# A change to a kernel

A Trainium2 kernel in raw Bass. Each change is traced through the code before it is run; then its result is given, and at the end why.

## The inputs

From the reference program:

~~~python
D_MODEL = 1024
BATCH = 1
SEQ = 512
DEPTH = 1
SB_HEADS = 8
SB_HEAD_DIM = 64
SB_WIDTH = SB_HEADS * SB_HEAD_DIM
SB_BLOCK = 128
GDN_HEADS = 4
GDN_HEAD_DIM = 128
GDN_WIDTH = GDN_HEADS * GDN_HEAD_DIM
GDN_CONV = 4
GDN_CHUNK = 64
D_MIX = SB_WIDTH + GDN_WIDTH
D_IN = 3 * SB_WIDTH + 4 * GDN_WIDTH + 2 * GDN_HEADS
PEER_HEADS = 8
PEER_NKEYS = 128
PEER_EXPERTS = PEER_NKEYS * PEER_NKEYS
PEER_DKEY = 256
PEER_HALF = PEER_DKEY // 2
PEER_TOPK = 16
PEER_TOKEN_BLOCK = 128
EPS = 1e-6
kernel_name = 'hybrid_stickbreak_gdn_peer'
_drawn_inputs = setup_inputs
def setup_inputs(seed: int = 0) -> dict:
    key = jax.random.key(seed)
    ks = jax.random.split(key, 17)
    f32 = jnp.float32
    L = DEPTH
    def nrm(k, shape, scale):
        return jax.random.normal(k, shape, f32) * scale
    def gain(k, shape):
        return 1.0 + 0.02 * jax.random.normal(k, shape, f32)
    dt = jnp.exp(jax.random.uniform(ks[8], (L, GDN_HEADS), f32, math.log(1e-3), math.log(1e-1)))
    return {
        'x': jax.random.normal(ks[0], (BATCH, SEQ, D_MODEL), f32),
        'norm1_g': gain(ks[1], (L, D_MODEL)),
        'w_in': nrm(ks[2], (L, D_MODEL, D_IN), D_MODEL ** -0.5),
        'sb_q_norm_g': gain(ks[3], (L, SB_HEAD_DIM)),
        'sb_k_norm_g': gain(ks[4], (L, SB_HEAD_DIM)),
        'sb_out_norm_g': gain(ks[5], (L, SB_HEAD_DIM)),
        'gdn_conv_w': nrm(ks[6], (L, GDN_CONV, 3 * GDN_WIDTH), GDN_CONV ** -0.5),
        'gdn_a_log': jnp.log(jax.random.uniform(ks[7], (L, GDN_HEADS), f32, 1.0, 16.0)),
        'gdn_dt_bias': dt + jnp.log(-jnp.expm1(-dt)),
        'gdn_out_norm_g': gain(ks[9], (L, GDN_HEAD_DIM)),
        'w_out': nrm(ks[10], (L, D_MIX, D_MODEL), D_MIX ** -0.5),
        'norm2_g': gain(ks[11], (L, D_MODEL)),
        'peer_w_q': nrm(ks[12], (L, D_MODEL, PEER_HEADS * PEER_DKEY), D_MODEL ** -0.5),
        'peer_keys1': nrm(ks[13], (L, PEER_HEADS, PEER_NKEYS, PEER_HALF), PEER_HALF ** -0.5),
        'peer_keys2': nrm(ks[14], (L, PEER_HEADS, PEER_NKEYS, PEER_HALF), PEER_HALF ** -0.5),
        'peer_u': nrm(ks[15], (L, PEER_EXPERTS, D_MODEL), D_MODEL ** -0.5),
        'peer_v': nrm(ks[16], (L, PEER_EXPERTS, D_MODEL), PEER_TOPK ** -0.5),
    }
def setup_inputs(seed=0):
    import zlib
    import numpy as np
    out = dict(_drawn_inputs(seed))
    spreads = {}
    factors = {'sb_q_norm_g': 5.552,
     'sb_k_norm_g': 6.448,
     'sb_out_norm_g': 3.399,
     'gdn_out_norm_g': 15.256,
     'norm2_g': 13.034}
    for name, (base, spread) in spreads.items():
        noise = np.random.default_rng([zlib.crc32(name.encode()), seed]).standard_normal(out[name].shape)
        drawn = base * np.exp(spread * noise) if base else spread * noise
        out[name] = __import__('jax').numpy.asarray(drawn.astype(out[name].dtype))
    for name, factor in factors.items():
        out[name] = (out[name] * factor).astype(out[name].dtype)
    return out
~~~

## The kernel

This version passes the check below. Parts that the changes do not touch are left out, as marked.

~~~python
import math
from contextlib import ExitStack
import concourse.bass as bass
from concourse import mybir
ALU = mybir.AluOpType
ACT = mybir.ActivationFunctionType
AX = mybir.AxisListType
F32 = mybir.dt.float32
I32 = mybir.dt.int32
U32 = mybir.dt.uint32
P = 128
D = 1024
T = 512
NT = T // P
DC = D // P
SBH, SBD = 8, 64
SBW = SBH * SBD
GH, GD = 4, 128
GW = GH * GD
CONV = 4
EPS = 1e-6
COL_GQ, COL_Z = 3 * SBW, 3 * SBW + 3 * GW
COL_AB = COL_Z + GW
PH, NKEYS, HALF, TOPK = 8, 128, 128, 16
KEY_BITS = 7
NS = 2 * PH
SEL = PH * TOPK
NEG = -1.0e30
LOWEST = -3.0e38
NL = 7
KB = 256
GT = 2
NG = NT // GT
TG = GT * P
BLOCK_COL = {"gq": COL_GQ, "gk": COL_GQ + GW, "gv": COL_GQ + 2 * GW, "z": COL_Z,
             "sq": 0, "sk": SBW, "sv": 2 * SBW}
CHANNELS = ("gq", "gk", "gv")
BLOCKS = [["gk", "gq", "gv", "z", "sk", "sq", "sv"], ["sk", "sq", "sv", "gk", "gq", "gv", "z"]]
WCOLS = 256
NBLK = 2 * len(BLOCKS[0])
NUNIT = 2 * NBLK
WRING = [3, 2]
AT_ONCE = [4, 2, 1, 1]
def step_heads(t, i):
    n = AT_ONCE[t]
    return [i % 2 + 2 * (hh + n * (i // 2)) for hh in range(n)]
UH = 2
UK = UH * TOPK
NQ = P // UK
LAG = UK + 4
UNITS = NT * PH // UH
ZG, ZW = 36, 32
CHOOSE_AT, CHOOSE_EVERY = SEL - 20, 14
LINKS = 13
def link_places():
    at = {}
    first = {(i, h): (i - 1) * SEL + CHOOSE_AT + CHOOSE_EVERY * h for i in range(1, NT) for h in range(PH)}
    first.update({(0, h): 24 + CHOOSE_EVERY * (h - 3) for h in range(3, PH)})
    first[0, 2] = 9
    for choice, n in first.items():
        for link in range(LINKS):
            at.setdefault(n + link, []).append(choice + (link,))
    for link in range(LINKS):
        at.setdefault(1 + link // 2, []).append((0, 1, link))
    return at
LINK_AT = link_places()
CHOICES = [(0, 0)] + sorted({choice[:2] for links in LINK_AT.values() for choice in links})
SOFT_BEFORE = 8
WEIGH_BEFORE, WEIGH_AFTER = [UK - 4, UK - 3, UK - 2], [1, 2, 3]
PAIRS = 9 * UK
QUAD = 4
QUADS = (NT * SEL - PAIRS) // QUAD
QUAD_ROWS = 9
SINGLE = NT * SEL - QUAD
HEAD_SOFT = 6
SOFT = {UK * (k + 1) - SOFT_BEFORE: k for k in range(PAIRS // UK)}
def consumed():
    count, out = 0, {}
    for n in range(NT * SEL + LAG):
        k, j = divmod(n - LAG, UK)
        if 0 <= k < PAIRS // UK and j % NQ == NQ - 1:
            for jj in range(j - NQ + 1, j + 1):
                count += 1
                out["v", k * UK + jj] = count
        q = (n - QUAD_ROWS - PAIRS) // QUAD
        if (n - QUAD_ROWS) % QUAD == 0 and 0 <= q < QUADS:
            for j in range(QUAD):
                count += 1
                out["pair", PAIRS + QUAD * q + j] = count
    return out
CONSUMED = consumed()
PAIR_KB = [130 + 8 * a for a in range(9)] + [48 + 8 * a for a in range(4)] + [16 + 8 * a for a in range(4)] + [203]
def pair_slots():
    free = {}
    for a in range(5):
        free[13 + a] = max(CONSUMED["v", n] for n in range(PAIRS) if n % 10 in (2 * a, 2 * a + 1))
    out, turns = {}, [0] * len(PAIR_KB)
    for n in range(PAIRS, NT * SEL):
        p = n - PAIRS
        slot = p if p < 13 else min(free, key=free.get)
        turns[slot] += 1
        out[n] = slot, turns[slot], free.get(slot, 0)
        free[slot] = CONSUMED["pair", n]
    return out
PAIR_AT = pair_slots()
def spread(main, extra):
    out, j = [], 0
    for i, m in enumerate(main):
        out.append(m)
        want = len(extra) * (i + 1) // len(main)
        out += extra[j:want]
        j = want
    return out
def unit(g, u):
    b, k = divmod(u, 2)
    return BLOCKS[g][b // 2], b % 2, k
def unit_of(g, name, part, k):
    return 4 * BLOCKS[g].index(name) + 2 * part + k
def inverse(t):
    return [("bc", t, 0), ("kk", t, 0)] + [(kind, t, lv) for lv in range(NL) for kind in ("x", "y")]
def recur(t):
    return [("nw", t, 0), ("vn", t, 0), ("os", t, 0), ("st", t, 0), ("on", t, 0)]
def stick(tiles, ahead):
    steps = [(t, i) for t in tiles for i in range(SBH // AT_ONCE[t])]
    out = []
    for k in range(len(steps) + ahead + 1):
        for kind, behind in (("z", 0), ("r", ahead), ("o", ahead + 1), ("sp", 1)):
            if 0 <= k - behind < len(steps):
                out.append((kind,) + steps[k - behind])
    return out
STICKS = [step[1:] for tiles in ([0, 1], [2, 3]) for step in stick(tiles, 2) if step[0] == "z"]
def route(t):
    return [("h2T", t, 0), ("h2T", t, 1), ("q", t, 0), ("q", t, 1), ("s", t, 0), ("q", t, 2), ("s", t, 1),
            ("q", t, 3), ("s", t, 2), ("s", t, 3)]
def first_group():
    after = {0: [("ga", 0, 0)], 1: [("silu", 0, 0), ("ga", 0, 1)], 4: [("silu", 0, 3), ("sqr", 0, 0)],
             5: [("ss", 0, 0), ("silu", 0, 4), ("ga", 0, 2)], 8: [("silu", 0, 7), ("sqr", 0, 1)],
             9: [("ss", 0, 1), ("silu", 0, 8)],
             10: [("silu", 0, 9), ("qk", 0, 0), ("qk", 1, 0)], 13: [("mv", 0, 0)], 14: [("mv", 1, 0), ("mk", 0, 0)],
             15: [("mk", 1, 0)], 18: [("sn", 0, 1)], 19: [("sn", 1, 1)], 20: [("sback", 0, 1)],
             21: [("sback", 1, 1)], 22: [("sn", 0, 0)], 23: [("sn", 1, 0)], 24: [("sback", 0, 0)], 25: [("sback", 1, 0)]}
    head, late = [], []
    for u in range(NUNIT):
        at = head if u <= 5 else late
        at.append(("proj", 0, u))
        at += after[u] if u in after else [("silu", 0, u - 1)] if 1 <= u <= 12 else []
    chains = []
    for a, b in zip(inverse(0), inverse(1)):
        chains += [a, b]
    out = [("xsq", 0, 0), ("xsc", 0, 0)] + [("ht", 0, i) for i in range(DC)] + head + spread(late, chains)
    out += [("z", 0, 0), ("z", 0, 1), ("nw", 0, 0), ("sp", 0, 0), ("r", 0, 0), ("vn", 0, 0), ("sp", 0, 1), ("r", 0, 1),
            ("o", 0, 0), ("os", 0, 0), ("o", 0, 1), ("osn", 0, 0), ("on", 0, 0), ("nw", 1, 0), ("st", 0, 0),
            ("z", 1, 0), ("z", 1, 1), ("sp", 1, 0), ("sp", 1, 1), ("mix", 0, 0), ("mix", 0, 1), ("r", 1, 0),
            ("wo", 0, 0), ("add", 0, 0), ("wo", 0, 1), ("add", 0, 1), ("n2", 0, 0), ("vn", 1, 0), ("z", 1, 2),
            ("os", 1, 0), ("st", 1, 0), ("h2T", 0, 0), ("h2T", 0, 1), ("r", 1, 1), ("sp", 1, 2), ("z", 1, 3), ("q", 0, 0),
            ("sp", 1, 3), ("s", 0, 0), ("choose", 0, 0), ("o", 1, 0), ("o", 1, 1), ("r", 1, 2), ("o", 1, 2),
            ("r", 1, 3), ("o", 1, 3), ("osn", 1, 0), ("on", 1, 0)]
    out += [("q", 0, 1), ("s", 0, 1), ("mix", 1, 0), ("mix", 1, 1), ("wo", 1, 0), ("wo", 1, 1), ("add", 1, 0), ("add", 1, 1),
            ("n2", 1, 0), ("xsq", 1, 0), ("q", 0, 2), ("s", 0, 2)]
    return out + [("h2T", 1, 0), ("h2T", 1, 1), ("q", 1, 0), ("s", 1, 0), ("q", 1, 1), ("s", 1, 1)]
HELD = {("st", 1, 0): 1, ("add", 1, 0): 8, ("add", 1, 1): 8, ("n2", 1, 0): 8}
LAST_QUERIES = {26: ("q", 0, 3), 27: ("s", 0, 3), 28: ("q", 1, 2), 29: ("s", 1, 2), 30: ("q", 1, 3), 31: ("s", 1, 3)}
def second_group():
    out = [("ht", 1, i) for i in range(DC)]
    norms = {5: [("sn", 2, 1)], 7: [("sback", 2, 1)], 8: [("sback", 3, 1)], 9: [("sn", 2, 0)],
             11: [("sback", 2, 0), ("sback", 3, 0)]}
    for u in range(12):
        out.append(("proj", 1, u))
        out += norms.get(u, [])
    out += stick([2, 3], 2) + [("osn", 2, 0), ("ga", 1, 0)]
    for u in range(12, NUNIT):
        out.append(("proj", 1, u))
        if 13 <= u <= 24:
            out.append(("silu", 1, u - 1))
        out += {13: [("ga", 1, 1)], 16: [("sqr", 1, 0)], 17: [("ss", 1, 0)], 18: [("ga", 1, 2)], 20: [("sqr", 1, 1)],
                23: [("ss", 1, 1)]}.get(u, [])
    cost = {"ht": 0.4, "proj": 1.7, "silu": 0.0, "sp": 0.5, "r": 0.5, "ga": 0.5, "sqr": 0.0, "ss": 0.7, "x": 0.8, "y": 0.8, "add": 0.8, "sn": 0.9, "sback": 0.6, "o": 0.5, "bc": 1.2,
            "kk": 0.8, "qk": 0.8, "mk": 0.6, "mv": 0.6, "nw": 0.8, "os": 1.2, "on": 1.2, "mix": 0.6, "wo": 2.0}
    return [(step, cost.get(step[0], 1.0)) for step in out]
SCALE_AT, BEGIN = 32, 40
DELTA = 143
LEVELS = DELTA + 8
RECUR = LEVELS + 4 * NL
MIXED = RECUR + 20
END = MIXED + 14
# ... lines 186 to 198 left out
def places():
    at = {}
    steps = second_group()
    for n, step in LAST_QUERIES.items():
        at.setdefault(n, []).append(step)
    at.setdefault(SCALE_AT, []).append(("xsc", 1, 0))
    total, done = sum(c for _, c in steps), 0.0
    for step, c in steps:
        at.setdefault(BEGIN + int(done / total * (DELTA - BEGIN)), []).append(step)
        done += c
    for n, step in delta_places():
        at.setdefault(n, []).append(step)
    at.setdefault(END + 1, []).append(("n2", 2, 0))
    for j, step in enumerate(route(2)):
        at.setdefault(END + 9 + 3 * j, []).append(step)
    at.setdefault(END + 26, []).append(("n2", 3, 0))
    for j, step in enumerate(route(3)):
        at.setdefault(END + 38 + 2 * j, []).append(step)
    return at
def banks_of(step, turn):
# ... lines 219 to 236 left out
    if kind in ("mix", "wo") or kind == "sback" and t >= GT:
        return [2 + turn % 2]
    if kind in ("ht", "proj", "ss", "sback") or kind == "ga" and i != 1:
        return [turn % 4 if t == 0 or kind == "sback" else 2 + turn % 2]
    return []
def layer_kernel(nc, x, norm1_g, w_in, w_ab, sb_q_norm_g, sb_k_norm_g, sb_out_norm_g, gdn_conv_w, gdn_a_log,
                 gdn_dt_bias, gdn_out_norm_g, w_out, norm2_g, peer_w_q, keys_t, peer_u, peer_v, peer_uv, out):
    x_d = x[0].rearrange("(t p) d -> p t d", p=P)
    out_d = out[0].rearrange("(t p) d -> p t d", p=P)
    w_out_d = w_out[0].rearrange("(c p) n -> p c n", p=P)
    w_q_d = peer_w_q[0].rearrange("(c p) n -> p c n", p=P)
    u_d, v_d = peer_u[0], peer_v[0]
    BEFORE, AT = first_group(), places()
    ORDER = BEFORE + [step for n in sorted(AT) for step in AT[n]]
    USE, filled_so_far, turn = {}, [0] * 8, 0
    for step in ORDER:
        got = banks_of(step, turn)
        for slot, b in enumerate(got):
            filled_so_far[b] += 1
            USE[step + (slot,)] = (b, filled_so_far[b])
        turn += len(got) == 1 and step[0] not in ("kk", "x", "mk", "nw", "qk", "y", "mv", "vn", "os", "st", "z", "o")
    BEFORE_USES = {b: max(n for step, (bb, n) in USE.items() if bb == b) for b in range(8)}
    UNITS_DONE = [step for step in ORDER if step[0] == "proj" and unit(step[1], step[2])[0] in CHANNELS]
    NORMED = [step for step in ORDER if step[0] == "sn"]
    with ExitStack() as ctx:
        def sb(name, shape, dt=F32):
            return ctx.enter_context(nc.sbuf_tensor(name, shape, dt))
        def sem(name):
            return ctx.enter_context(nc.semaphore(name))
        arena = sb("arena", [P, 211 * KB])
        def at(kb, *shape):
            n = math.prod(shape)
            o = int(kb * KB)
            v = arena[:, o:o + n]
            if len(shape) == 2:
                v = v.rearrange("p (a b) -> p a b", a=shape[0])
            elif len(shape) == 3:
                v = v.rearrange("p (a b c) -> p a b c", a=shape[0], b=shape[1])
            return v
        xs = at(0, NT, D)
        S = at(189, GH, P)
        lv_mask = at(191, NL, P)
        sv = [at(194.5, GT, SBW), at(166, GT, SBW)]
        skT = [at(198.5, SBH // 2, TG), at(162, SBH // 2, TG)]
        swap = at(202.5, P)
        sb_mask, nones = at(186, P), at(186.5, P)
        wab = at(187.5, DC, 2 * GH)
        halo = at(187.75, 3 * GH, CONV - 1)
        rs_k, rq, rq2, brs, lnrs = (at(188 + 0.0625 * i, NT, GH) for i in range(5))
        xsc, xss = at(188.375, NT), at(188.5625, NT)
        ea, nea = at(188.4375, GH), at(188.5, GH)
        hT = [at(16, DC, TG), at(138, DC, TG)]
        wbuf = [[at(24 + 8 * i, DC, WCOLS) for i in range(3)], [at(146 + 8 * i, DC, WCOLS) for i in range(2)]]
        junk = [[at(16, D), at(20, D)], [at(170, D), at(174, D)]]
        diag = [at(126, GT, P), at(178, GT, P)]
        raw = [[at(138, TG + CONV - 1), at(139.03125, TG + CONV - 1)], [at(134, TG + CONV - 1), at(135.03125, TG + CONV - 1)]]
        conv = [[at(140.25, TG), at(141.25, TG)], [at(182, TG), at(183, TG)]]
        gkT = [at(112, GH, TG), at(162, GH, TG)]
        gqT = [at(116, GH, TG), at(166, GH, TG)]
        gvT = [at(120, GH, TG), at(170, GH, TG)]
        ztok = [at(170, GT, GW), at(174, GT, GW)]
        stage = {"sk": [at(142.25, GT, SBW), at(174, GT, SBW)], "sq": [at(146.25, GT, SBW), at(178, GT, SBW)]}
        squares = [at(150.25, GT, SBW), at(182, GT, SBW)]
        gsq = [at(154.25, GH, TG), at(178, GH, TG)]
        sqT = [at(174, SBH // 2, TG), at(170, SBH // 2, TG)]
        ez = [[at(122, 512), at(124, 512)], [at(174, 512), at(176, 512)]]
        sp_ = [ez[0], [at(178, 512), at(180, 512)]]
        wts = [[at(126, 512), at(128, 512)], [at(182, 512), at(184, 512)]]
        osb = [at(178, GT, SBW), at(130, GT, SBW)]
        og = [at(182, GT, GW), at(134, GT, GW)]
        def of_tiles(i0, i1, i2, i3):
            return [at(k, GH, P) for k in (i0, i1, i2, i3)]
        decT, kbT, AT_, TI, XW = (of_tiles(48 + 2 * i, 58 + 2 * i, 138 + 2 * i, 110 + 2 * i if i < 4 else 194.5) for i in range(5))
        TT, qdT, attnT = (of_tiles(96 + 2 * i, 80 + 2 * i, 148 + 2 * i, 196.5 + 2 * i) for i in range(3))
        kd, kbe, vb, nwT = (of_tiles(102 + 2 * i, 86 + 2 * i, 154 + 2 * i, 154 + 2 * i) for i in range(4))
        nv = of_tiles(110, 94, 182, 182)
        og_sq = [at(k, GW) for k in (205, 209, 184, 184)]
        osb_sq = [at(203, SBW), at(207, SBW), at(182, GT, SBW)]
        mixT = [at(k, DC, P) for k in (203, 207, 118, 118)]
        h2 = [at(102, D)] * (NT - 1) + [xs[:, 0]]
        w_out_s = [[at(48 + 4 * c, D) for c in range(DC)], [at(k, D) for k in (194.5, 198.5, 178, 110, 114, 162, 166, 170)]]
        w_q_h = [[at(k + 4 * c, NS * HALF // 2) for c in range(DC)] for k in (16, 138)]
        w_q_s = [at(138 + 8 * c, NS * HALF) for c in range(DC)]
        keysT = at(130, NS, NKEYS)
        UB, VB = 8, 10
        v_row = [at(16 + 4 * i if i < 8 else 203 + 4 * (i - 8), D) for i in range(VB)]
        u_row = [at(48 + 4 * i, D) for i in range(UB)]
        pair_row = [at(k, 2 * D) for k in PAIR_KB]
        FIRST = 8
        first_row = [at(k, D) for k in (122, 126, 174, 80, 84, 170, 178, 182)]
        EARLY, EARLY_AT = 8, 29
        zrows = [at(80, UK * ZG), at(84.5, UK * ZG)]
        eid = [at(89 + 0.5 * i, SEL).bitcast(U32) for i in range(2)]
        gates = [at(90 + 0.5 * i, SEL) for i in range(2)]
        dots, gel, wt = (at(91 + 0.5 * i, SEL) for i in range(3))
        eidT = [at(92.5 + 0.125 * i, UK).bitcast(U32) for i in range(2 * PH // UH)]
        wT = at(93.5, UK)
        top = at(94, 2, TOPK)
        topi = at(94.25, 2, TOPK).bitcast(U32)
        best, esum, erec = (at(94.5 + i * 0.0625, TOPK) for i in (0, 3, 4))
        ids = at(94.5625, 2 * TOPK)
        pos = at(95, TOPK).bitcast(U32)
        posk, code = at(95.0625, 2, TOPK).bitcast(U32), at(95.1875, 2, TOPK).bitcast(U32)
        rest = at(96, 2, NKEYS)
        cand, crest = at(97, TOPK * TOPK), at(98, TOPK * TOPK)
        differ = at(99, 2 * TOPK * TOPK).bitcast(U32).rearrange("p (a m n) -> p a m n", a=2, m=TOPK)
        g2b = at(106, D)
        diag_w = [at(106 + 2 * i, QUAD, P) for i in range(2)]
        quad_w = [at(94.8125 + 0.0625 * i, QUAD) for i in range(2)]
        qs = [at(110, NS, P), at(122, NS, P)]
        h2T = [at(k, DC, P) for k in (118, 182, 118, 118)]
        iota = sb("iota", [P, TOPK], U32)
        ident = sb("ident", [P, P])
        ones = sb("ones", [P, P])
        ntri_ge = sb("ntri_ge", [P, P])
        tri_gt = sb("tri_gt", [P, P])
        tri_le = sb("tri_le", [P, P])
        causal_add = sb("causal_add", [P, P])
        g1c = sb("g1c", [P, DC])
        sgc = sb("sgc", [P, 3])
        ggc = sb("ggc", [P, 1])
        cwc = sb("cwc", [P, 3 * GH, CONV])
        abc = sb("abc", [P, 2 * GH])
        st = sb("st", [P, 4, 32])
        quarter = st[:, 3, 32 - NQ:]
        ab = sb("ab", [P, NT, 2 * GH])
        gt = sb("gt", [P, 10, NT, GH])
        g_, beta, ngc, egc, nbe, ekd, etot, gt1, gt2, gt3 = (gt[:, i] for i in range(10))
        psum = ctx.enter_context(nc.psum_tensor("psum", [P, 8, 512], F32))
        bank = [psum[:, i] for i in range(8)]
        h2p = [psum[:, b:b + 2].rearrange("p a b -> p (a b)") for b in (4, 4, 4, 0)]
        y_bank = [(6, 7)] * (NT - 1) + [(2, 3)]
        u_in = [sem(f"u_in{i}") for i in range(UB)]
        v_in = [sem(f"v_in{i}") for i in range(VB)]
        first_in = [sem(f"first_in{i}") for i in range(FIRST)]
        pair_in = [sem(f"pair_in{i}") for i in range(len(PAIR_KB))]
        last_in = [sem(f"last_in{i}") for i in range(QUAD)]
        w_block_in = [[sem(f"w{g}{i}_in") for i in range(WRING[g])] for g in range(NG)]
        x_in = [sem(f"x{t}_in") for t in range(NT)]
        bank_full = [sem(f"bank{b}_full") for b in range(8)]
        bank_read = [sem(f"bank{b}_read") for b in range(8)]
        s = {n: sem(n) for n in (
            "ident_rdy", "consts", "g1_in", "par_in", "wab_in", "wout_in", "wo_part", "wq_in", "keys_in", "g2_in",
            "xss_rdy", "diag_rdy", "conv_done", "silu_done", "gsq_rdy", "rs_rdy", "gate_dve", "gate_act",
            "sq_rdy", "snorm", "qd_rdy", "decT_add", "dec_rdy", "s_rdy", "on_rdy", "osq_rdy", "osn_rdy",
            "l_rdy", "sp_rdy", "r_ps",
            "h2_rdy", "h2p_rdy", "e_out", "u_free", "v_free",
            "linked", "weighed", "gel_rdy", "z_clear", "e_head", "recip", "gel4", "scaled", "spread", "y_half", "y_out", "last_out", "stored")}
        def filled(kind, t, i=0, slot=0):
            b, n = USE[kind, t, i, slot]
            return bank_full[b], n
        def read(kind, t, i=0, slot=0):
            b, n = USE[kind, t, i, slot]
            return bank_read[b], n
        def bank_for(kind, t, i=0, slot=0):
            return bank[USE[kind, t, i, slot][0]]
        def heads(v):
            return v.rearrange("p (h i) -> p h i", h=GH)
        def half_of(v, lv, second):
            return v.rearrange("p (n two z) -> p n two z", two=2, z=1 << lv)[:, :, second]
        def halves_of(v, lv, second):
            return v.rearrange("p h (n two z) -> p (h n) two z", two=2, z=1 << lv)[:, :, second]
        def linked(t, h, link):
            return s["linked"], CHOICES.index((t, h)) * LINKS + link + 1
        def of(g):
            return slice(g * GT, (g + 1) * GT)
        def u_place(n):
            if n >= PAIRS:
                slot, turn_, _ = PAIR_AT[n]
                return pair_row[slot][:, 0:D], pair_in[slot], turn_
            if n < FIRST:
                return first_row[n], first_in[n], 1
            return u_row[n % UB], u_in[n % UB], (n - FIRST) // UB + 1
        def v_place(n):
            return v_row[n % VB], v_in[n % VB], n // VB + 1, CONSUMED["v", n - VB] if n >= VB else 0
        def unit_rows(j):
            group, place = j % NQ, j // NQ
            return group, place, group * (UK // NQ) + place
        pars = [(cwc[:], gdn_conv_w),
                (abc[:, 0:GH], gdn_a_log[0].partition_broadcast(P)),
                (abc[:, GH:2 * GH], gdn_dt_bias[0].partition_broadcast(P)),
                (ggc[:], gdn_out_norm_g[0].rearrange("(p o) -> p o", o=1))]
        for k, g in enumerate((sb_q_norm_g, sb_k_norm_g, sb_out_norm_g)):
            for half in range(2):
                pars.append((sgc[half * SBD:(half + 1) * SBD, k:k + 1], g[0].rearrange("(p o) -> p o", o=1)))
        block = ctx.enter_context(nc.Block())
        @block.sync
        def _(sp):
            def w_block(g, b):
                block_ = BLOCK_COL[BLOCKS[g][b // 2]] // WCOLS + b % 2
                slot = b % WRING[g]
                if b >= WRING[g]:
                    sp.wait_ge(*filled("proj", g, 2 * (b - WRING[g]) + 1))
                sp.dma_start(wbuf[g][slot], w_in[block_]).then_inc(w_block_in[g][slot], 16)
# ... lines 431 to 491 left out
        def _(pool):
            pool.memset(ones[:], 1.0)
            pool.drain()
            def tri(dst, src, op, base, cm, step, fill):
                return pool.affine_select(out=dst, in_=src, compare_op=op, fill=fill, base=base,
                                          pattern=[[step, P]], channel_multiplier=cm)
# ... lines 498 to 500 left out
            pool.memset(causal_add[:], 0.0)
            pool.memset(lv_mask, 1.0)
            pool.memset(halo, 0.0)
            pool.drain()
            tri(ntri_ge[:], nones, ALU.is_ge, 0, 1, -1, 0.0)
            tri(tri_gt[:], ones[:], ALU.is_gt, 0, 1, -1, 0.0)
            tri(tri_le[:], ones[:], ALU.is_ge, 0, -1, 1, 0.0)
            tri(causal_add[:], causal_add[:], ALU.is_ge, 0, -1, 1, NEG)
            tri(sb_mask, sb_mask, ALU.is_gt, 0, -1, 1, NEG)
            pool.affine_select(out=quarter, in_=ones[:, 0:NQ], compare_op=ALU.is_ge, fill=0.0, base=0,
                               pattern=[[-UK, NQ]], channel_multiplier=1)
            for lv in range(NL):
                z = 1 << lv
                n = P // (2 * z)
                m = lv_mask[:, lv].rearrange("p (b h z) -> p b h z", b=n, h=2)
                pool.memset(m[:, :, 1], 0.0)
                pool.drain()
                pool.affine_select(out=m, in_=m, compare_op=ALU.is_ge, fill=0.0, base=-z,
                                   pattern=[[-2 * z, n], [0, 2], [0, z]], channel_multiplier=1)
                pool.drain()
                pool.affine_select(out=m, in_=m, compare_op=ALU.is_ge, fill=0.0, base=2 * z - 1,
                                   pattern=[[2 * z, n], [0, 2], [0, z]], channel_multiplier=-1)
            pool.affine_select(out=quarter, in_=quarter, compare_op=ALU.is_ge, fill=0.0, base=UK - 1,
                               pattern=[[UK, NQ]], channel_multiplier=-1)
            pool.tensor_copy(swap.rearrange("p (r q) -> p r q", q=NQ), ident[:].rearrange("p (q r) -> p r q", q=NQ))
            pool.iota(iota[:], pattern=[[NKEYS, TOPK]], base=0, channel_multiplier=0,
                      allow_small_or_imprecise_dtypes=True)
            pool.drain()
            pool.engine_nop().then_inc(s["consts"], 1)
            def gather_u(i, c):
                n = i * SEL + c
                if c % TOPK == 0:
                    pool.wait_ge(*linked(i, c // TOPK, 11))
                if n == 0:
                    pool.wait_ge(*filled("o", 1, SBH // AT_ONCE[1] - 1))
                elif n == 3:
                    pool.wait_ge(*filled("st", 1))
                elif n == 5:
                    pool.wait_ge(s["on_rdy"], 2)
                elif n == 6:
                    for half in range(2):
                        pool.wait_ge(*filled("mix", 1, half))
                elif FIRST <= n < FIRST + UB - 1:
                    pool.wait_ge(s["wo_part"], n - FIRST + 1)
                elif n == FIRST + UB - 1:
                    pool.wait_ge(*filled("wo", 1, 1))
                if n >= FIRST + UB:
                    pool.wait_ge(s["u_free"], n - UB + 1)
                row, landed, _ = u_place(n)
                pool.indirect_dma_start(row, None, u_d, bass.IndirectOffsetOnAxis(ap=eid[i % 2][:, c:c + 1], axis=0)
                                        ).then_inc(landed, 16)
            def gather_v(k, j):
                n = k * UK + j
                at_ = unit_rows(j)[2]
                if j == 0:
                    pool.wait_ge(*linked(k * UH // PH, k * UH % PH + UH - 1, 12))
                row, landed, _, free = v_place(n)
                if free > 0:
                    pool.wait_ge(s["v_free"], free)
                pool.indirect_dma_start(row, None, v_d,
                                        bass.IndirectOffsetOnAxis(ap=eidT[k % (2 * PH // UH)][:, at_:at_ + 1], axis=0)
                                        ).then_inc(landed, 16)
            def gather_pair(n):
                i, c = divmod(n, SEL)
                slot, _, free = PAIR_AT[n]
                if c % TOPK == 0:
                    pool.wait_ge(*linked(i, c // TOPK, 11))
                if n == PAIRS:
                    pool.wait_ge(*filled("s", NT - 1, 3))
                elif n == PAIRS + 1:
                    pool.wait_ge(*filled("q", NT - 1, 3))
                elif 9 <= n - PAIRS < 13:
                    pool.wait_ge(s["u_free"], PAIRS - UB + 2 * (n - PAIRS - 9) + 2)
                if free:
                    pool.wait_ge(s["v_free"], free)
                which = bass.IndirectOffsetOnAxis(ap=eid[i % 2][:, c:c + 1], axis=0)
                if n < SINGLE:
                    pool.indirect_dma_start(pair_row[slot], None, peer_uv, which).then_inc(pair_in[slot], 16)
                else:
                    pool.indirect_dma_start(pair_row[slot][:, 0:D], None, u_d, which).then_inc(pair_in[slot], 16)
            for n in range(NT * SEL):
                if n >= PAIRS:
                    gather_pair(n)
                else:
                    gather_u(*divmod(n, SEL))
                if n == UK // 2:
                    pool.memset(zrows[0], 0.0)
                    pool.memset(zrows[1], 0.0).then_inc(s["z_clear"], 1)
                if n == EARLY_AT:
                    pool.wait_ge(*filled("q", 1, 1))
                if EARLY_AT <= n < EARLY_AT + EARLY:
                    gather_v(*divmod(n - EARLY_AT, UK))
                if LAG + EARLY <= n < LAG + PAIRS:
                    gather_v(*divmod(n - LAG, UK))
            for n in range(SINGLE, NT * SEL):
                i, c = divmod(n, SEL)
                pool.indirect_dma_start(pair_row[PAIR_AT[n][0]][:, D:2 * D], None, v_d,
                                        bass.IndirectOffsetOnAxis(ap=eid[i % 2][:, c:c + 1], axis=0)
                                        ).then_inc(last_in[n - SINGLE], 16)
        @block.tensor
        def _(pe):
            def claim(kind, t, i=0, slot=0):
                b, n = USE[kind, t, i, slot]
                if n > 1:
                    pe.wait_ge(bank_read[b], n - 1)
                return bank[b]
            def project(g, u):
                name, part, k = unit(g, u)
                slot, b = u // 2 % WRING[g], u // 2
                ps = claim("proj", g, u)
                if k == 0:
                    pe.wait_ge(w_block_in[g][slot], 16 * (b // WRING[g] + 1))
                w = wbuf[g][slot]
                for dc in range(DC):
                    if u == 0:
                        pe.wait_ge(*read("ht", g, dc))
                    if name in CHANNELS:
                        mm = pe.matmul(ps[:, 0:TG], w[:, dc, k * P:(k + 1) * P], hT[g][:, dc], start=dc == 0, stop=dc == DC - 1)
                    else:
                        mm = pe.matmul(ps[:, 0:WCOLS], hT[g][:, dc, k * P:(k + 1) * P], w[:, dc], start=dc == 0, stop=dc == DC - 1)
                mm.then_inc(filled("proj", g, u)[0], 1)
            def gate_steps(g, i):
                if i == 0:
                    ps = claim("ga", g, 0)
                    pe.wait_ge(s["wab_in"], 16)
                    for dc in range(DC):
                        pe.wait_ge(*read("ht", g, dc))
                    for k in range(GT):
                        for dc in range(DC):
                            mm = pe.matmul(ps[:, k * 2 * GH:(k + 1) * 2 * GH], hT[g][:, dc, k * P:(k + 1) * P], wab[:, dc],
                                           start=dc == 0, stop=dc == DC - 1)
                    mm.then_inc(filled("ga", g, 0)[0], 1)
                elif i == 2:
                    ps = claim("ga", g, 2)
                    pe.wait_ge(s["consts"], 1)
                    pe.wait_ge(s["gate_dve"], 3 * g + 2)
                    gall = g_[:, of(g)].rearrange("p t h -> p (t h)")
                    n = GT * GH
                    pe.matmul(ps[:, 0:n], tri_le[:], gall, start=True, stop=True)
                    pe.matmul(ps[:, n:2 * n], tri_gt[:], gall, start=True, stop=True)
                    pe.matmul(ps[:, 2 * n:3 * n], ones[:], gall, start=True, stop=True).then_inc(filled("ga", g, 2)[0], 1)
            def attention(kind, t, i):
                n, w = STICKS.index((t, i)), AT_ONCE[t] * P
                width = (t + 1) * w
                g = t // GT
                if kind == "z":
                    ps = claim("z", t, i)
                    if i == 0:
                        pe.wait_ge(s["consts"], 1)
                        for tt in range(g * GT, t + 1):
                            pe.wait_ge(*read("sback", tt, 1))
                        pe.wait_ge(*read("sback", t, 0))
                    pe.matmul(ps[:, t * w:width], ident[:], sb_mask.unsqueeze(1).to_broadcast([P, AT_ONCE[t], P]),
                              start=True, stop=False, skip_group_check=True)
                    for kb in range(t + 1):
                        for hh, h in enumerate(step_heads(t, i)):
                            r = slice((h % 2) * SBD, (h % 2 + 1) * SBD)
                            mm = pe.matmul(ps[:, kb * w + hh * P:kb * w + (hh + 1) * P],
                                           skT[kb // GT][r, h // 2, kb % GT * P:(kb % GT + 1) * P],
                                           sqT[g][r, h // 2, t % GT * P:(t % GT + 1) * P],
                                           start=False, stop=False, skip_group_check=True)
                    mm.then_inc(filled("z", t, i)[0], 1)
                elif kind == "r":
                    ps, src = bank_for("z", t, i), sp_[g][n % 2]
                    pe.wait_ge(s["sp_rdy"], n + 1)
                    mm = pe.matmul(ps[:, 0:width], ntri_ge[:], src[:, 0:width], start=False, stop=t == 0, skip_group_check=True)
                    for k2 in range(1, t + 1):
                        mm = pe.matmul(ps[:, 0:k2 * w].rearrange("p (k c) -> p k c", k=k2), nones,
                                       src[:, k2 * w:(k2 + 1) * w].unsqueeze(1).to_broadcast([P, k2, w]),
                                       start=False, stop=k2 == t, skip_group_check=True)
                    mm.then_inc(s["r_ps"], 1)
                else:
                    ps = claim("o", t, i)
                    if i == 0:
                        for u in range(unit_of(g, "sv", 0, 0), unit_of(g, "sv", 1, 1) + 1):
                            pe.wait_ge(*read("proj", g, u))
                    pe.wait_ge(*read("z", t, i))
                    for hh, h in enumerate(step_heads(t, i)):
                        for kb in range(t + 1):
                            mm = pe.matmul(ps[:, hh * SBD:(hh + 1) * SBD], wts[g][n % 2][:, kb * w + hh * P:kb * w + (hh + 1) * P],
                                           sv[kb // GT][:, kb % GT, h * SBD:(h + 1) * SBD], start=kb == 0, stop=kb == t)
                    mm.then_inc(filled("o", t, i)[0], 1)
            def delta(kind, t, i):
                g = t // GT
# ... lines 685 to 774 left out
            def step_(kind, t, i):
# ... lines 776 to 793 left out
                elif kind == "sback":
                    ps = claim("sback", t, i)
                    pe.wait_ge(s["snorm"], NORMED.index(("sn", min(t, GT), i)) + 1)
                    for c in range(SBH // 2):
                        mm = pe.transpose(ps[:, c * P:(c + 1) * P], stage["sk" if i else "sq"][t // GT][:, t % GT, c * P:(c + 1) * P],
# ... lines 799 to 802 left out
                elif kind == "mix":
                    ps = claim("mix", t, i)
                    if i == 0:
                        pe.wait_ge(s["osn_rdy"], min(t, GT) + 1)
                    else:
                        pe.wait_ge(s["on_rdy"], t + 1)
# ... lines 809 to 864 left out
            def load_y(i):
                if 0 < i < NT - 1:
                    pe.wait_ge(s["y_out"], 2 * i)
                else:
                    for b in y_bank[i]:
                        pe.wait_ge(bank_read[b], BEFORE_USES[b])
                for half in range(2):
                    pe.wait_ge(*read("wo", i, half))
                    pe.matmul(bank[y_bank[i][half]], swap, xs[:, i, half * 512:(half + 1) * 512], start=True,
                              stop=False, skip_group_check=True)
# ... lines 875 to 893 left out
            def quad_rows(q):
                pe.wait_ge(s["spread"], q + 1)
                for j in range(QUAD):
                    n = PAIRS + QUAD * q + j
                    i, c = divmod(n, SEL)
                    if n >= SINGLE:
                        pe.wait_ge(last_in[n - SINGLE], 16)
# ... lines 901 to 908 left out
            for step in BEFORE:
                step_(*step)
            for n in range(NT * SEL + LAG):
                i, c = divmod(n - LAG - 2, SEL)
                if c == 0 and 0 <= i < NT - 1:
                    load_y(i)
                if n == (NT - 1) * SEL:
                    load_y(NT - 1)
                for step in AT.get(n, []):
                    step_(*step)
                k, j = divmod(n - LAG, UK)
                if 0 <= k < PAIRS // UK and j % NQ == NQ - 1:
                    rows(k, j - NQ + 1)
# ... lines 922 to 925 left out
        def _(act):
# ... lines 927 to 963 left out
            def silu(g, u):
                name, part, k = unit(g, u)
                n = UNITS_DONE.index(("proj", g, u))
                act.wait_ge(s["conv_done"], n + 1)
                dst = {"gk": gkT, "gq": gqT, "gv": gvT}[name][g][:, 2 * part + k]
                act.activation(dst, conv[g][n % 2], ACT.Silu).then_inc(s["silu_done"], 1)
# ... lines 970 to 1102 left out
            def soft(k):
                v = gates[k * UK // SEL % 2][:, k * UK % SEL:k * UK % SEL + UK]
                act.wait_ge(*linked(k * UH // PH, k * UH % PH + UH - 1, 7))
                act.activation(v, v, ACT.Exp).then_inc(s["e_out"], 1)
            def finish(i):
                for half in range(2):
                    if half:
                        act.wait_ge(s["v_free"], SEL * (i + 1))
                    else:
                        act.wait_ge(s["y_half"], i + 1)
                    act.copy(xs[:, i, half * 512:(half + 1) * 512], bank[y_bank[i][half]]).then_inc(s["y_out"], 1)
            def load_h2(i):
                act.wait_ge(s["h2_rdy"], i + 1)
                if 0 < i < NT - 1:
                    act.wait_ge(s["u_free"], i * SEL)
                else:
                    for b in (4, 5) if i == 0 else (0, 1):
                        act.wait_ge(bank_read[b], BEFORE_USES[b])
                for half in range(2):
                    ins = act.copy(h2p[i][:, half * 512:(half + 1) * 512], h2[i][:, half * 512:(half + 1) * 512])
                ins.then_inc(s["h2p_rdy"], 1)
            def gelu(k):
                c = slice(k % (SEL // UK) * UK, (k % (SEL // UK) + 1) * UK)
                act.wait_ge(s["u_free"], (k + 1) * UK)
                act.activation(gel[:, c], dots[:, c], ACT.Gelu).then_inc(s["gel_rdy"], 1)
            def soft_head(hp):
                i, c = divmod(PAIRS + TOPK * hp, SEL)
                v = gates[i % 2][:, c:c + TOPK]
                act.preload_act_table_set("natural_log_exp_and_others")
                act.wait_ge(*linked(i, c // TOPK, 7))
                act.activation(v, v, ACT.Exp, accum_out=esum[:, 4 + hp % 4:5 + hp % 4]).then_inc(s["e_head"], 1)
                act.preload_act_table_set("gelu_and_others")
            def gelu_quad(q):
                n = PAIRS + QUAD * q
                c = n % SEL
                act.wait_ge(s["u_free"], n + QUAD)
                act.activation(gel[:, c:c + QUAD], dots[:, c:c + QUAD], ACT.Gelu).then_inc(s["gel4"], 1)
            def spread_quad(q):
                act.wait_ge(s["scaled"], q + 1)
                if q >= 2:
                    act.wait_ge(s["v_free"], CONSUMED["pair", PAIRS + QUAD * (q - 1) - 1])
                for j in range(QUAD):
                    ins = act.activation(diag_w[q % 2][:, j], swap, ACT.Copy, scale=quad_w[q % 2][:, j:j + 1])
                ins.then_inc(s["spread"], 1)
            for step in BEFORE:
                step_(*step)
            for n in range(NT * SEL + 1):
                i, c = divmod(n, SEL)
                if i and c == 0 and i < NT - 1:
                    load_h2(i)
# ... lines 1153 to 1160 left out
                if n == PAIRS + 10:
                    load_h2(NT - 1)
                if i in (1, 2) and c == LAG:
                    finish(i - 1)
                if n == (NT - 1) * SEL + QUAD_ROWS + 2:
# ... lines 1166 to 1168 left out
                if n in SOFT:
                    soft(SOFT[n])
                for step in AT.get(n, []):
                    step_(*step)
            spread_quad(QUADS - 1)
# ... lines 1174 to 1179 left out
        def _(dve):
# ... lines 1181 to 1232 left out
            def gate_steps(g, i):
                tiles = of(g)
                if i == 0:
# ... lines 1236 to 1241 left out
                    dve.drain()
                    dve.scalar_tensor_tensor(gt2[:, tiles], gt1[:, tiles], -1.0, gt1[:, tiles], ALU.mult, ALU.min).then_inc(s["gate_dve"], 1)
                elif i == 1:
                    dve.wait_ge(s["gate_act"], 2 * g + 1)
                    dve.drain()
                    dve.scalar_tensor_tensor(gt1[:, tiles], gt1[:, tiles], 0.0, gt2[:, tiles], ALU.max, ALU.add)
                    dve.tensor_scalar(gt3[:, tiles], gt3[:, tiles], 1.0, None, ALU.add)
                    dve.tensor_scalar(nea, ea, -1.0, None, ALU.mult)
# ... lines 1250 to 1294 left out
            def attention(t, i):
                n, g = STICKS.index((t, i)), t // GT
                width = (t + 1) * AT_ONCE[t] * P
                e, z = ez[g][n % 2][:, 0:width], bank_for("z", t, i)[:, 0:width]
                dve.wait_ge(s["l_rdy"], n + 1)
                if n >= 2:
                    dve.wait_ge(s["r_ps"], n - 1)
                dve.scalar_tensor_tensor(sp_[g][n % 2][:, 0:width], z, 0.0, e, ALU.max, ALU.add).then_inc(s["sp_rdy"], 1)
            def delta(kind, t, i):
                g = t // GT
# ... lines 1305 to 1437 left out
            def choose(t, h, link):
# ... lines 1439 to 1445 left out
                if link == 0:
                    for a in range(2):
                        ins = dve.max(top[:, a, 0:8], scores[a])
                elif link == 1:
                    for a in range(2):
                        dve.max_index(topi[:, a, 0:8], top[:, a, 0:8], scores[a])
                        ins = dve.match_replace(rest[:, a], top[:, a, 0:8], scores[a], LOWEST)
                elif link == 2:
                    for a in range(2):
                        ins = dve.max(top[:, a, 8:16], rest[:, a])
                elif link == 3:
                    for a in range(2):
# ... lines 1458 to 1460 left out
                elif link == 4:
                    ins = dve.max(best[:, 0:8], cand)
                elif link == 5:
                    dve.max_index(pos[:, 0:8], best[:, 0:8], cand)
                    ins = dve.match_replace(crest, best[:, 0:8], cand, LOWEST)
                elif link == 6:
                    ins = dve.max(best[:, 8:16], crest)
                elif link == 7:
                    dve.max_index(pos[:, 8:16], best[:, 8:16], crest)
# ... lines 1470 to 1478 left out
                elif link == 10:
                    ins = dve.tensor_reduce(ids, differ.rearrange("p a m n -> p (a m) n"), AX.X, ALU.min)
                elif link == 11:
                    ins = dve.scalar_tensor_tensor(into_id[:, c], ids[:, 0:TOPK], float(NKEYS), ids[:, TOPK:], ALU.mult, ALU.add)
# ... lines 1483 to 1518 left out
            def weigh_head(hp):
                dve.wait_ge(s["e_head"], hp + 1)
                dve.reciprocal(erec[:, 4 + hp % 4:5 + hp % 4], esum[:, 4 + hp % 4:5 + hp % 4]).then_inc(s["recip"], 1)
            def scale_quad(q):
                n = PAIRS + QUAD * q
                i, c = divmod(n, SEL)
                hp = (n - PAIRS) // TOPK
                dve.wait_ge(s["gel4"], q + 1)
                dve.wait_ge(s["recip"], hp + 1)
                if q >= 2:
                    dve.wait_ge(s["spread"], q - 1)
                dve.scalar_tensor_tensor(quad_w[q % 2], gel[:, c:c + QUAD], erec[:, 4 + hp % 4:5 + hp % 4], gates[i % 2][:, c:c + QUAD],
                                         ALU.mult, ALU.mult).then_inc(s["scaled"], 1)
# ... lines 1532 to 1536 left out
            for n in range(NT * SEL):
                i, c = divmod(n, SEL)
                if i and c == 0:
                    dve.wait_ge(s["h2p_rdy"], i + 1)
# ... lines 1541 to 1543 left out
                for step in HELD:
                    if HELD[step] == n:
                        step_(*step)
                for step in AT.get(n, []):
                    step_(*step)
                for link in LINK_AT.get(n, []):
                    choose(*link)
                if UK <= n < PAIRS + UK and c % UK in WEIGH_AFTER:
# ... lines 1552 to 1561 left out
_OUTS = ((1, T, D), "float32")
def kernel(**inputs):
# ... lines 1564 to 1578 left out
    for name in ("x", "norm1_g", "w_in", "w_ab", "sb_q_norm_g", "sb_k_norm_g", "sb_out_norm_g", "gdn_conv_w", "gdn_a_log",
# ... lines 1580 to 1582 left out
        args.append(nc.dram_tensor(f"in_{name}", v.shape, _mybir.dt.from_np(v.dtype), kind="ExternalInput").ap())
    out = nc.dram_tensor("out_0", _OUTS[0], _mybir.dt.from_np(_np.dtype(_OUTS[1])), kind="ExternalOutput").ap()
# ... lines 1585 to 1588 left out
~~~

## The check

Each version is built for the chip and then run in the instruction-level simulator with its race detector on. The run must end, and the outputs must be finite and agree with the reference within bounds. A version can fail by a data race, a semaphore race, a deadlock, NaN or inf, wrong values, a read of memory that it has not written, or a refusal by the build. The simulator fills memory that was never written with NaN and refuses most reads of bytes that still belong to an earlier tile.

## Change 1, to the kernel above

~~~diff
--- before.py
+++ after.py
@@ -89,6 +89,14 @@
                 out["pair", PAIRS + QUAD * q + j] = count
     return out
 CONSUMED = consumed()
+def v_steps():
+    at = {}
+    for n in range(PAIRS):
+        step = EARLY_AT + n if n < EARLY else n + LAG + min(V_BEHIND, max(0, (n - 48) // 8), (PAIRS - 1 - n) // 8)
+        at.setdefault(step, []).append(n)
+    return at
+EARLY, EARLY_AT, V_BEHIND = 8, 29, 6
+V_AT = v_steps()
 PAIR_KB = [130 + 8 * a for a in range(9)] + [48 + 8 * a for a in range(4)] + [16 + 8 * a for a in range(4)] + [203]
 def pair_slots():
     free = {}
@@ -324,7 +332,6 @@
         pair_row = [at(k, 2 * D) for k in PAIR_KB]
         FIRST = 8
         first_row = [at(k, D) for k in (122, 126, 174, 80, 84, 170, 178, 182)]
-        EARLY, EARLY_AT = 8, 29
         zrows = [at(80, UK * ZG), at(84.5, UK * ZG)]
         eid = [at(89 + 0.5 * i, SEL).bitcast(U32) for i in range(2)]
         gates = [at(90 + 0.5 * i, SEL) for i in range(2)]
@@ -588,10 +595,8 @@
                     pool.memset(zrows[1], 0.0).then_inc(s["z_clear"], 1)
                 if n == EARLY_AT:
                     pool.wait_ge(*filled("q", 1, 1))
-                if EARLY_AT <= n < EARLY_AT + EARLY:
-                    gather_v(*divmod(n - EARLY_AT, UK))
-                if LAG + EARLY <= n < LAG + PAIRS:
-                    gather_v(*divmod(n - LAG, UK))
+                for m in V_AT.get(n, []):
+                    gather_v(*divmod(m, UK))
             for n in range(SINGLE, NT * SEL):
                 i, c = divmod(n, SEL)
                 pool.indirect_dma_start(pair_row[PAIR_AT[n][0]][:, D:2 * D], None, v_d,
~~~

### Trace

1. The diff, hunk by hunk.
 - Hunk 1 adds module-level `v_steps()`, the constants `EARLY, EARLY_AT, V_BEHIND = 8, 29, 6` and the table `V_AT`, from pool iteration to `peer_v` row numbers.
 - Hunk 2 deletes the local `EARLY, EARLY_AT = 8, 29`.
 - Hunk 3 replaces the two conditional `gather_v` calls with a walk over `V_AT.get(n, [])`. It touches the issue times of DMAs into `v_row`, with `v_in`, `v_free`, `linked` and `eidT`.

2. Names. `v_steps` reads `EARLY`, `EARLY_AT`, `V_BEHIND`, `LAG` and `PAIRS` when called. `V_AT = v_steps()` stands after the constants' line, and `LAG = UK + 4 = 36` and `PAIRS = 288` stand above. Inside the kernel the remaining use `if n == EARLY_AT` now finds the module name with the same value.

3. Is every row gathered once and in order?
 - Rows 0..7 go at steps 29..36, as before. Row 8 has delay min(6, max(0, -5), 34) = 0 and goes at 44, as before.
 - Row 56 has delay 1 and goes at 93; row 96 has delay 6 and goes at 138.
 - Row 239 has (287-239)//8 = 6 and goes at 281; row 240 has delay 5 and also goes at 281, appended after 239.
 - Row 287 has delay 0 and goes at 323, below 512.
 Steps never decrease, so rows issue in numeric order and no row is lost. The turn count `n // VB + 1` on each `v_in` still matches.

4. Can a later gather overwrite a row early or meet another increment of its semaphore? The wait `pool.wait_ge(s["v_free"], free)` with `CONSUMED["v", n - VB]` remains inside `gather_v`. `CONSUMED` follows the tensor queue's order, which the diff leaves alone. Each `v_in` therefore has one DMA in flight, as the Trainium skill's DMA page asks (one semaphore per in-flight slot). Starting later cannot weaken the first-use guard `filled("q", 1, 1)` at step 29 either.

5. Does the pool now hold back a V row behind a wait that needs that V row? In the middle region the tensor engine at iteration n needs V rows up to n-36, issued at pool step at most n+6. Before that stands `gather_u(n+6)`, which waits `u_free` for (n+6)-8+1 = n-1, meaning row products 0..n-2. Example: row 163 is used at tensor iteration 199 and issued at pool step 205, after `u_free >= 198`, which covers row 197. Vector iterations up to 197 use `AT` steps numbered at most 197. The tensor loop runs its `AT` steps before `rows`, so those precede the stall at 199. The order is forward; the margin shrinks from eight to two. The row-product code itself is left out.

6. Could `linked` waits close a cycle? For tile i from 1 on, head h, link 11 runs at vector iteration 128i-20+14h+11, and pool needs it at 128i+16h. At i=1, h=0 this is 119 against pool 128. Pool 128 holds back V row 86 (delay (86-48)//8 = 4, step 126) only if later; row 88 has delay 5 and goes at 129, and is used in the group ending at row 91, tensor iteration 127. Vector 119 is earlier than 127, so no loop. The wait `linked(..., 12)` at j = 0 is now met later and is easier.

7. ACT's `finish(0)` runs at iteration 164 and waits `v_free >= 128`. Row 127 goes at 127+36+6 = 169, after `gather_u(169)` needing `u_free >= 162`, rows up to 161. ACT has already done its `AT` steps up to 163, so vector iterations up to 161 are not starved by `AT` work. `finish(1)` at 292 needs row 255, now at 255+36+4 = 295. Pool 288..295 are pair gathers waiting for `s`/`q` of tile 3 (tensor steps at most 269) and link 11 of head (2,2) at vector 275. That closes too.

8. `load_y(1)` at tensor iteration 166 waits `y_out >= 2`, from `finish(0)`. That depends on rows done at tensor iteration 163, earlier in the same queue. No loop.

9. Handing V slots to pairs: does a pair gather wait for V rows not yet issued? Pair gathers precede V gathers in one pool step.
 - Pair 301 reuses a slot of quad 0, consumed at tensor 297, after rows up to 259 (tensor 295). Row 259 goes at 259+36+3 = 298, before 301.
 - Pair 305 needs quad 1 at tensor 301, rows up to 263, issued at 302.
 - Pair 309 needs rows up to 267, issued at 305. Pair 313: 271, issued at 309. Pair 317: 275, issued at 312.
 - Pair 321 takes slot 17 (KB 203, V rows 8 and 9), free after row 279 at tensor 315. Row 279 goes at 316.
 The taper `(PAIRS - 1 - n) // 8` keeps all these forward. Rows 281..287 have delay 0 and go at 317..323; they precede the pairs that take their slots.

10. Are pairs 297..300 stalled? They wait `u_free` of 282..288. Row 259 behind them at 298 needs products up to 283, and those wait on tensor steps far earlier than 295.

11. `eidT` is read later. A unit's slot returns eight units, two tiles, later: unit 0's slot is rewritten by link 12 of (2,0), vector iteration 128+108+12 = 248, or of (2,1), 262. Unit 0's rows 0..31 have no delay and go by step 67. Unit 7's rows go by 295, before any link of tile 3. Pool's later `v_free` waits, followed by its u gathers, carry the completion of those rows to vector. `choose` is partly left out.

12. `zrows` and `weigh`: the guard is in omitted lines. With two buffers, reuse for unit k asks for unit k-2 consumed. Its last row 32k-33 goes no later than pool 32k+9, needing products through 32k+1; weighing for k starts after 32k+28. That is a forward dependency. Two buffers also mean unit k-1 need not be finished, but the exact wait is not visible.

13. Weighing it. No bytes, operands or semaphore totals change; only pool order does. The sole plausible fault is a deadlock. The riskiest access is the gather of a delayed V row behind `gather_u(n+6)`; `pool.wait_ge(s["u_free"], n - UB + 1)` with UB = 8 over V_BEHIND = 6 leaves its prerequisite before the stalled tensor iteration. Races are closed by the unchanged `v_free` wait. The forecast is a pass, with the omitted vector lines as the residual risk.

Verdict before the run: it passes the check (chance of passing: 87 in 100).

### Result

The version passed the check. It also gave the right result on a Trainium2 chip.

## Why change 1 passed

A near version deadlocked:

~~~text
DeadlockException: Deadlock detected!
simulate(): machine quiescent with 44 timeline(s) still parked — deadlock:
  core 0 I-11918: parked on SemWait { wait: SyncWait { sync_type: semaphore, id: 126, ant_name: Some("pair_in0"), wait_mode: sem_ge_imm, wait_value: Some(32), wait_reg: None }, receive_overhead_ns: 7 }
  core 0 I-203: parked on SemWait { wait: SyncWait { sync_type: semaphore, id: 218, ant_name: Some("y_out"), wait_mode: sem_ge_imm, wait_value: Some(5), wait_reg: None }, receive_overhead_ns: 0 }
[cut]
~~~

From that version to this one:

~~~diff
--- before.py
+++ after.py
@@ -93,5 +93,5 @@
     at = {}
     for n in range(PAIRS):
-        step = EARLY_AT + n if n < EARLY else n + LAG + min(V_BEHIND, max(0, (n - 48) // 8))
+        step = EARLY_AT + n if n < EARLY else n + LAG + min(V_BEHIND, max(0, (n - 48) // 8), (PAIRS - 1 - n) // 8)
         at.setdefault(step, []).append(n)
     return at
~~~

The riskiest place is where pairs take over row slots, because `gather_pair(n)` runs before that step's `gather_v` calls on the same Pool queue.

Pair 301 (p = 13) takes slot 0, first used by pair 288, whose consumption is count 261 (260 rows, 0..259, come first). So Pool waits `v_free >= 261`, which needs row 259 consumed by the tensor engine.

In the passing version `(PAIRS - 1 - n) // 8` gives row 259 a delay of 3, step 298, three steps before pair 301.

The near version lacks that term. Row 259 keeps delay 6, step 259+36+6 = 301, and stands behind `gather_pair(301)` in the same iteration. Pool waits for a count that needs a row Pool has not issued: a cycle.

The message agrees: `pair_in0` parked at 32 is the second turn of slot 0, hence pair 301. The parked instruction is likely its reader. `y_out` at 5 is likely a downstream waiter, since `finish(2)` is never reached.

The rule comes from the code: Pool's printed program order together with `CONSUMED`. Of the pairs that wait on `v_free`, which start at 301, pairs 301, 305, 309, 313, 317 and 321 are the first to need rows 259, 263, 267, 271, 275, 279, issued at 298, 302, 305, 309, 312, 316, each earlier.

The trace in hindsight. Step 9 decided it: it put row 259 at step 298, before pair 301, and named the taper as what keeps the order forward. That is exactly where the near version stopped. The recount agrees with steps 5, 7 and 10 as well: `u_free` 198 at pool step 205, rows 127 and 255 at 169 and 295, and pairs 297..300 waiting 282..288. Steps 5 and 6 rely partly on unseen vector work, step 11 on the partly omitted `choose`, and step 12 on the omitted `zrows` guard; the simulator pass settles those doubts for the simulator, and the chip run gave the right result.

To carry over. When gathers are issued later on a queue that also carries waits on their consumption, check at the hand-over of slots that every row counted in a wait value is issued before that wait, including the order of calls within one iteration.
